# A change to a kernel

A Trainium2 kernel in Tile. Each change is traced through the code before it is run; then its result is given, and at the end why.

## The inputs

From the reference program:

~~~python
D_MODEL = 1024
BATCH = 1
SEQ = 1024
DEPTH = 1
N_HEADS_A = 4
HEAD_QK = 64
HEAD_V = 2 * HEAD_QK
ATTN_WIDTH = N_HEADS_A * HEAD_V
Q_BLOCK = 128
CONV_WIDTH = 512
CONV_KERNEL = 31
Q_COLS = N_HEADS_A * 2 * HEAD_QK
K_COLS = N_HEADS_A * 2 * HEAD_QK
V_COLS = ATTN_WIDTH
GLU_COLS = 2 * CONV_WIDTH
GATE_COLS = 2 * D_MODEL
IN_COLS = Q_COLS + K_COLS + V_COLS + GLU_COLS + GATE_COLS
D_FF = ((8 * D_MODEL + 3 * 256 - 1) // (3 * 256)) * 256
N_BUCKETS = 32
MAX_EXACT = 16
MAX_DISTANCE = 128
EPS = 1e-6
NEG_INF = -1e30
kernel_name = 'hybrid_diffattn_conformer_adaln_block'
_first_inputs = setup_inputs
_narrow_inputs = setup_inputs
~~~

The reference program's inputs, by name, type and shape:

~~~text
x: float32 [1, 1024, 1024]
c: float32 [1, 1024]
w_ada: float32 [1, 1024, 6144]
b_ada: float32 [1, 6144]
norm1_g: float32 [1, 1024]
norm2_g: float32 [1, 1024]
final_g: float32 [1024]
w_in: float32 [1, 1024, 4608]
lambda_q1: float32 [1, 64]
lambda_k1: float32 [1, 64]
lambda_q2: float32 [1, 64]
lambda_k2: float32 [1, 64]
rel_bias: float32 [32, 4]
attn_sub_g: float32 [1, 128]
w_o_attn: float32 [1, 512, 1024]
conv_w: float32 [1, 31, 512]
conv_b: float32 [1, 512]
conv_ln_g: float32 [1, 512]
conv_ln_b: float32 [1, 512]
w_o_conv: float32 [1, 512, 1024]
b_o_conv: float32 [1, 1024]
w_out: float32 [1, 1024, 1024]
w_ffn_in: float32 [1, 1024, 5632]
w_ffn_out: float32 [1, 2816, 1024]
~~~

## The kernel

This version passes the check below.

~~~python
import math
from contextlib import ExitStack
import concourse.bass as bass
import concourse.tile as tile
from concourse import mybir
from concourse.masks import make_identity
from concourse._compat import with_exitstack
F32 = mybir.dt.float32
F32R = mybir.dt.float32r
AF = mybir.ActivationFunctionType
ALU = mybir.AluOpType
AX = mybir.AxisListType
P = 128
S = 1024
D = 1024
KD = D // P
H = 4
DQ = 64
CONV = 31
NCV = 4
DFF = 2816
NFF = DFF // P
EPS = 1e-6
LAM_INIT = 0.8 - 0.6 * math.exp(0.0)
N_BUCKETS = 32
HB = 512
NSLOT = 32
NXS = 8
E2A = 500
NAD = 3
NWV = 2
NXB = 8
QC = 4
W1 = 4
W2 = 12
QL = 1
NCA = 1
CVB = 512
PLAN = ("F8 S7 F5 S6 F5 N7 N6 C4 S5 F4 T3,0,1 F2 C4 S4 F1 T3,2,3 N5 N4 F3 V3 C4 F3 T2,0,1 S3 F2 T2,2 S2 F2 N3 N2 V2 F3 T1,0,1 S1 F1 Z1 C4 "
        "S0 V1 F3 N1 N0 F3 T0,0 F3 V0 C6 F3 Z0")
AP = 7000
AP2 = 0
AO = 1
AO2 = 0
AW = 2
CN = 7
A_MAX = 2.0 ** 64 * (1.0 - 2.0 ** -24)
SQ_MAX = 2.0 ** 118 * (1.0 - 2.0 ** -20)
O_BADA = 0
O_N1G = 48
O_N2G = 56
O_FG = 64
O_CB = 72
O_LNG = 76
O_LNB = 80
O_BOC = 84
O_SUBG = 92
O_CW = 93
N_VEC = O_CW + NCV * CONV
@with_exitstack
def tile_hybrid_block(ctx: ExitStack, tc: tile.TileContext, xT, vecs, cvec, lamv, relb, bsel, bmask, jrev,
                      w_ada, w_v, w_in, w_oa, w_oc, w_out, w_fi, w_fo, outT):
    nc = tc.nc
    V, A, G = nc.vector, nc.scalar, nc.gpsimd
    class Ordered:
        chain = None
        def matmul(self, *args, **kw):
            return self.run(nc.tensor.matmul, *args, **kw)
        def transpose(self, *args, **kw):
            return self.run(nc.tensor.transpose, *args, **kw)
        def run(self, f, *args, **kw):
            return self.chain(f, *args, **kw) if self.chain else f(*args, **kw)
    T = Ordered()
    const = ctx.enter_context(tc.tile_pool(name="const", bufs=1))
    wp = ctx.enter_context(tc.tile_pool(name="wp", bufs=2))
    tp = ctx.enter_context(tc.tile_pool(name="tp", bufs=4))
    sp = ctx.enter_context(tc.tile_pool(name="sp", bufs=NSLOT))
    dp = ctx.enter_context(tc.tile_pool(name="dp", bufs=1, space=bass.MemoryType.DRAM))
    def slot(name, dt=F32):
        return sp.tile([P, S], dt, tag="s4", name=name)
    def t2(name, dt=F32):
        return tp.tile([P, HB], dt, tag="t2", name=name)
    def table(name, after):
        with tc.issue_after(after.ins):
            return A.preload_act_table_set(name)
    def ln_exp_table(after):
        return table("natural_log_exp_and_others", after)
    def hf_sl(hf):
        return slice(hf * HB, (hf + 1) * HB)
    def split_hi(dst, src, scale=1.0):
        return A.activation(dst, src, AF.Copy, scale=scale)
    def split(hi, lo, src):
        split_hi(hi, src)
        V.tensor_tensor(out=lo, in0=src, in1=hi.bitcast(F32), op=ALU.subtract)
    def modulate(hi, lo, tmp, x, rstd, scale, shift):
        V.scalar_tensor_tensor(out=tmp, in0=x, scalar=scale, in1=rstd, op0=ALU.mult, op1=ALU.mult)
        A.activation(hi, tmp, AF.Identity, bias=shift)
        V.scalar_tensor_tensor(out=lo, in0=tmp, scalar=shift, in1=hi.bitcast(F32), op0=ALU.add, op1=ALU.subtract)
    class Chain:
        last = None
        def __call__(self, f, *args, **kw):
            if self.last is None:
                self.last = f(*args, **kw)
            else:
                with tc.issue_after(self.last.ins):
                    self.last = f(*args, **kw)
            return self.last
    def load_w(src, n, name, eng=V):
        raw = wp.tile([P, D], F32, tag="wraw", name=f"wr_{name}")
        hi = wp.tile([P, D], F32R, tag="whi", name=f"wh_{name}")
        lo = wp.tile([P, D], F32R, tag="wlo", name=f"wl_{name}")
        nc.sync.dma_start(raw[:, :n], src)
        split_hi(hi[:, :n], raw[:, :n])
        eng.tensor_tensor(out=lo[:, :n], in0=raw[:, :n], in1=hi.bitcast(F32)[:, :n], op=ALU.subtract)
        return hi, lo
    def mm3(out, sh, sl, mh, ml, start, stop):
        T.matmul(out, sh, mh, start=start, stop=False)
        T.matmul(out, sh, ml, start=False, stop=False)
        T.matmul(out, sl, mh, start=False, stop=stop)
    def gemm_cols(ps, w, acts, cs):
        n = len(acts)
        for k, (ah, al) in enumerate(acts):
            ks = slice(k * P, (k + 1) * P)
            mm3(ps, w[0][:, ks], w[1][:, ks], ah[:, cs], al[:, cs], k == 0, k == n - 1)
    def gemm_half(ps, w, acts, hf):
        gemm_cols(ps, w, acts, hf_sl(hf))
    def sum_squares(st, m, src, n=KD, dve=False):
        sq = t2("sq")[:, 0:st.shape[-1]]
        if dve:
            last = V.tensor_tensor(out=sq, in0=src, in1=src, op=ALU.mult)
        else:
            last = A.activation(sq, src, AF.Square)
        if m == 0:
            sum_squares.acc = sq
        elif m < n - 1:
            V.tensor_tensor(out=sum_squares.acc, in0=sum_squares.acc, in1=sq, op=ALU.add)
        if m >= n - 2:
            T.matmul(st, ones, sq if m == n - 1 else sum_squares.acc, start=(m == n - 2), stop=(m == n - 1))
        return last
    def rstd_from(pss, scale, after=None):
        if after is not None:
            table("natural_log", after)
        rs = []
        for ps in pss:
            r = t2("rstd")[:, 0:ps.shape[-1]]
            rs.append(r)
            lns = A.activation(r, ps, AF.Ln, bias=eps, scale=scale)
        with tc.issue_after(lns.ins):
            for r in rs:
                A.activation(r, r, AF.Exp, scale=-0.5)
        return rs
    def col(g, k):
        return cols[:, g * KD + k:g * KD + k + 1]
    def ada_sum(g, k, ch, run=lambda f, *a, **kw: f(*a, **kw)):
        i = g * KD + k
        part = tp.tile([P, 1], F32, tag="part", name="part", bufs=4)
        for j, (acc, init) in enumerate(((col(g, k), bada[:, i:i + 1]), (part, 0.0))):
            js = hf_sl(j)
            run(V.tensor_tensor_reduce, out=ch[:, js], in0=ch[:, js], in1=crow[:, js], scale=1.0, scalar=init,
                                   op0=ALU.mult, op1=ALU.add, accum_out=acc)
        if g in (1, 4):
            og = (O_N1G if g == 1 else O_N2G) + k
            run(V.scalar_tensor_tensor, out=col(g, k), in0=col(g, k), scalar=part, in1=vec[:, og:og + 1], op0=ALU.add,
                                   op1=ALU.mult)
        else:
            run(V.tensor_tensor, out=col(g, k), in0=col(g, k), in1=part, op=ALU.add)
    ada_todo = [(g, k) for g in (2, 4, 3, 5) for k in range(KD)]
    def ada_step(pool, bufs, low):
        if ada_todo:
            g, k = ada_todo.pop(0)
            prio = tc.cur_priority
            tc.cur_priority = prio + low
            ch = pool.tile([P, D], F32, tag="ada1", name="ada1", bufs=bufs)
            nc.sync.dma_start(ch, w_ada[g, k])
            ada_sum(g, k, ch)
            tc.cur_priority = prio
    def conv_steps(p):
        cv.append(slot(f"cv{p}"))
        cw = O_CW + p * CONV
        for a in range(0, S, CVB):
            out = cv[p]
            V.tensor_scalar(out=out[:, a:a + CVB], in0=u[p][:, a:a + CVB], scalar1=vec[:, cw + CONV - 1:cw + CONV],
                            scalar2=vec[:, O_CB + p:O_CB + p + 1], op0=ALU.mult, op1=ALU.add)
            yield
            for s in range(1, CONV):
                lo = max(a, s)
                V.scalar_tensor_tensor(out=out[:, lo:a + CVB], in0=u[p][:, lo - s:a + CVB - s],
                                       scalar=vec[:, cw + CONV - 1 - s:cw + CONV - s], in1=out[:, lo:a + CVB],
                                       op0=ALU.mult, op1=ALU.add)
                yield
    def advance(steps, n):
        while n and steps:
            try:
                next(steps[0])
                n -= 1
            except StopIteration:
                steps.pop(0)
    convs = []
    vec = const.tile([P, N_VEC], F32, name="vec")
    nc.sync.dma_start(vec, vecs)
    ident = const.tile([P, P], F32, name="ident")
    ones = const.tile([P, P], F32, name="ones")
    G.memset(ones, 1.0)
    make_identity(nc, ident)
    eps = const.tile([P, 1], F32, name="eps")
    G.memset(eps, EPS)
    eps64 = const.tile([P, 1], F32, name="eps64")
    G.memset(eps64, EPS * 2.0 ** -64)
    heps = const.tile([P, 1], F32, name="heps")
    G.memset(heps, EPS * 2.0 ** -3)
    crow = const.tile([P, D], F32, name="crow")
    nc.sync.dma_start(crow[0:1, :], cvec)
    bada = const.tile([P, 6 * KD], F32, name="bada")
    V.tensor_copy(bada, vec[:, O_BADA:O_BADA + 6 * KD])
    for g in (1, 4):
        V.tensor_scalar(out=bada[:, g * KD:(g + 1) * KD], in0=bada[:, g * KD:(g + 1) * KD], scalar1=1.0, scalar2=None,
                        op0=ALU.add)
    cols = const.tile([P, 6 * KD], F32, name="cols")
    hhi = [slot(f"hhi{k}", F32R) for k in range(KD)]
    hlo = [slot(f"hlo{k}", F32R) for k in range(KD)]
    hacts = list(zip(hhi, hlo))
    vf = []
    aT = []
    u = []
    cv = []
    with tc.tile_pool(name="psS", bufs=2, space=bass.MemoryType.PSUM) as psS, \
            tc.tile_pool(name="psG", bufs=2, space=bass.MemoryType.PSUM) as psG, \
            tc.tile_pool(name="psT", bufs=2, space=bass.MemoryType.PSUM) as psT:
        def bankT(name):
            return psT.tile([P, HB], F32, tag="T", name=name)
        def bankG(name):
            return psG.tile([P, HB], F32, tag="G", name=name)
        def rms_stat(get, dve=False):
            ps = bankT("stat")
            for k in range(KD):
                sum_squares(ps, k, get(k), KD, dve and k % 2)
            return rstd_from([ps], 1.0 / D)[0]
        def make_h(k, hf, xf, rstd):
            hs = hf_sl(hf)
            modulate(hhi[k][:, hs], hlo[k][:, hs], xf, xf, rstd, col(1, k), col(0, k))
        def qk_tiles(h):
            return ([slot(f"qp{h}{j}", F32R) for j in range(2)], [slot(f"kd{h}{j}", F32R) for j in range(2)],
                    slot(f"kl{h}", F32R))
        def rows(j):
            return slice(j * DQ, (j + 1) * DQ)
        def evac_q(ps, qk, hf):
            hs = hf_sl(hf)
            for j in range(2):
                q = qk[0][j]
                split_hi(q[rows(j), hs], ps[rows(j)], -0.125)
                V.scalar_tensor_tensor(out=q[rows(1 - j), hs], in0=ps[rows(j)], scalar=-0.125,
                                       in1=q.bitcast(F32)[rows(j), hs], op0=ALU.mult, op1=ALU.subtract)
        def evac_k(ps, qk, hf):
            hs = hf_sl(hf)
            for j in range(2):
                kd = qk[1][j]
                split_hi(kd[rows(j), hs], ps[rows(j)])
                split_hi(kd[rows(1 - j), hs], ps[rows(j)])
                V.tensor_tensor(out=qk[2][rows(j), hs], in0=ps[rows(j)], in1=kd.bitcast(F32)[rows(j), hs],
                                op=ALU.subtract)
        def evac_v(ps, t):
            for h in range(H):
                split_hi(vf[h][:, t * P:(t + 1) * P], ps[:, h * P:(h + 1) * P])
        with tc.tile_pool(name="st", bufs=2) as st:
            def xtile(k, hf):
                t = st.tile([P, HB], F32, tag="xs", name=f"xs{k}", bufs=NXB)
                nc.sync.dma_start(t, xT[k][:, hf_sl(hf)])
                return t
            def ada_load(k):
                adas.append([])
                for g in range(2):
                    ch = st.tile([P, D], F32, tag="ada", name="adac", bufs=NAD)
                    nc.sync.dma_start(ch, w_ada[g, k])
                    adas[k].append(ch)
            def wv_load(k):
                wr = st.tile([P, D], F32, tag="wvr", name="wvr", bufs=NWV)
                nc.sync.dma_start(wr.rearrange("p (a n) -> p a n", a=2), w_v[k:k + 2].rearrange("a p n -> p a n"))
                return wr
            def wv_hi(k):
                wh = slot(f"wvh{k}", F32R)
                act(split_hi, wh, wvr[k // 2])
                wvh.extend([wh[:, 0:HB], wh[:, HB:S]])
                wvs.append(wh)
            def wv_lo(k):
                wl = slot(f"wvl{k}", F32R)
                pool(G.tensor_tensor, out=wl, in0=wvr[k // 2], in1=wvs[k // 2].bitcast(F32), op=ALU.subtract)
                wvl.extend([wl[:, 0:HB], wl[:, HB:S]])
            def wqk_load():
                for j in range(2):
                    raw = wp.tile([P, D], F32, tag="wraw", name="wqk")
                    nc.sync.dma_start(raw, w_in[j * H])
                    wqr.append(raw)
            def wqk_split(j):
                hi = wp.tile([P, D], F32R, tag="whi", name="wqkh")
                lo = wp.tile([P, D], F32R, tag="wlo", name="wqkl")
                act(split_hi, hi, wqr[j])
                pool(G.tensor_tensor, out=lo, in0=wqr[j], in1=hi.bitcast(F32), op=ALU.subtract)
                wqk.append((hi, lo))
            act, vec_, pool, pe = (Chain() for _ in range(4))
            adas, wvh, wvl, wvs, wvr, wqr, wqk, xs1 = [], [], [], [], [], [], [], []
            xs = [xtile(k, 0) for k in range(KD)]
            ada_load(0)
            wvr.append(wv_load(0))
            ada_load(1)
            act(A.preload_act_table_set, "silu_and_others")
            warm = bankT("warm")
            for _ in range(W1):
                pe(T.matmul, warm[:, 0:P], ones, ones, start=True, stop=True)
            bcs = [bankG("crow") for _ in range(2)]
            for j in range(2):
                pe(T.matmul, bcs[j], ones[0:1, :], crow[0:1, hf_sl(j)], start=True, stop=True)
            for _ in range(W2):
                pe(T.matmul, warm[:, 0:P], ones, ones, start=True, stop=True)
            ps = bankT("stat")
            sqs = []
            for k in range(KD):
                sq = t2("sq")
                sqs.append(sq)
                act(A.activation, sq, xs[k], AF.Square)
                if 0 < k < KD - 1:
                    vec_(V.tensor_tensor, out=sqs[0], in0=sqs[0], in1=sq, op=ALU.add)
                if k >= KD - 2:
                    pe(T.matmul, ps, ones, sqs[0] if k == KD - 2 else sq, start=(k == KD - 2), stop=(k == KD - 1))
            for j in range(2):
                act(A.activation, crow[:, hf_sl(j)], bcs[j], AF.Silu)
            act(A.preload_act_table_set, "natural_log_exp_and_others")
            r0 = t2("rstd")
            act(A.activation, r0, ps, AF.Ln, bias=eps, scale=1.0 / D)
            act(A.activation, r0, r0, AF.Exp, scale=-0.5)
            wv_hi(0)
            qk = qk_tiles(0)
            vps = [psS.tile([P, S], F32, tag="S", name="vacc") for _ in range(2)]
            gps = [bankG("g0q"), bankG("g0k")]
            hs = hf_sl(0)
            stat1 = []
            def xn(k):
                if k == 0:
                    vec_(V.tensor_tensor, out=xs[k], in0=xs[k], in1=r0, op=ALU.mult)
                elif k < KD:
                    pool(G.tensor_tensor, out=xs[k], in0=xs[k], in1=r0, op=ALU.mult)
            def lo0(k):
                vec_(V.tensor_tensor, out=hlo[k][:, hs], in0=xs[k], in1=hhi[k].bitcast(F32)[:, hs], op=ALU.subtract)
            for g in range(2):
                ada_sum(g, 0, adas[0][g], vec_)
            for k in range(3):
                xn(k)
            for k in range(KD):
                act(A.activation, xs[k], xs[k], AF.Identity, bias=col(0, k), scale=col(1, k))
                act(split_hi, hhi[k][:, hs], xs[k])
                if k == 0:
                    wv_lo(0)
                if k + 2 < KD:
                    ada_load(k + 2)
                if k % 2 == 0 and k + 2 < KD:
                    wvr.append(wv_load(k + 2))
                if k == QL - 1:
                    wqk_load()
                if k + 1 < KD:
                    ada_sum(0, k + 1, adas[k + 1][0], vec_)
                lo0(k)
                if k + 1 < KD:
                    ada_sum(1, k + 1, adas[k + 1][1], vec_)
                if k % 2 == 1 and k + 1 < KD:
                    wv_hi(k + 1)
                    wv_lo(k + 1)
                xn(k + 3)
                if QL <= k < QL + 2:
                    wqk_split(k - QL)
                for t in range(4):
                    tcs = slice(t * P, (t + 1) * P)
                    o = vps[t // 2][:, hf_sl(t % 2)]
                    T.matmul(o, hhi[k][:, tcs], wvh[k], start=(k == 0), stop=False)
                    T.matmul(o, hlo[k][:, tcs], wvh[k], start=False, stop=False)
                    T.matmul(o, hhi[k][:, tcs], wvl[k], start=False, stop=(k == KD - 1))
                for i in range((k - QC) * KD // (KD - QC), (k + 1 - QC) * KD // (KD - QC)) if k >= QC else ():
                    ks = slice(i * P, (i + 1) * P)
                    for j, w in enumerate(wqk):
                        mm3(gps[j], w[0][:, ks], w[1][:, ks], hhi[i][:, 0:HB], hlo[i][:, 0:HB], i == 0, i == KD - 1)
                xs1.append(xtile(k, 1))
            vf.extend(slot(f"vf{h}") for h in range(H))
            rstd1 = rms_stat(lambda k: xs1[k])
            for t in range(4):
                evac_v(vps[t // 2][:, hf_sl(t % 2)], t)
            evac_q(gps[0], qk, 0)
            evac_k(gps[1], qk, 0)
            for k in range(KD):
                make_h(k, 1, xs1[k], rstd1)
            gps = [bankG("g1q"), bankG("g1k")]
            vps = [psS.tile([P, S], F32, tag="S", name="vacc") for _ in range(2)]
            for k in range(KD):
                ks = slice(k * P, (k + 1) * P)
                for j, w in enumerate(wqk):
                    mm3(gps[j], w[0][:, ks], w[1][:, ks], hhi[k][:, HB:S], hlo[k][:, HB:S], k == 0, k == KD - 1)
                for t in range(4, 8):
                    tcs = slice(t * P, (t + 1) * P)
                    mm3(vps[t // 2 - 2][:, hf_sl(t % 2)], hhi[k][:, tcs], hlo[k][:, tcs], wvh[k], wvl[k],
                        k == 0, k == KD - 1)
            evac_q(gps[0], qk, 1)
            evac_k(gps[1], qk, 1)
            for t in range(4, 8):
                evac_v(vps[t // 2 - 2][:, hf_sl(t % 2)], t)
        ax = ctx.enter_context(ExitStack())
        wt = ax.enter_context(tc.tile_pool(name="wt", bufs=8))
        Bw = wt.tile([P, H, 2 * P], F32, name="Bw", tag="Bw", bufs=1)
        nlam = const.tile([P, 1], F32, name="nlam")
        g08 = const.tile([P, 1], F32, name="g08")
        lt = t2("lt")[:, 0:4 * DQ].rearrange("p (a n) -> p a n", a=4)
        nc.sync.dma_start(lt, lamv.partition_broadcast(P))
        le = tp.tile([P, 2], F32, tag="le", name="le", bufs=1)
        for j in range(2):
            V.tensor_tensor(out=lt[:, 2 * j, :], in0=lt[:, 2 * j, :], in1=lt[:, 2 * j + 1, :], op=ALU.mult)
            V.tensor_reduce(out=le[:, j:j + 1], in_=lt[:, 2 * j, :], axis=AX.X, op=ALU.add)
        A.activation(le, le, AF.Exp)
        V.tensor_tensor(out=nlam, in0=le[:, 0:1], in1=le[:, 1:2], op=ALU.subtract)
        V.tensor_scalar(out=nlam, in0=nlam, scalar1=LAM_INIT, scalar2=-1.0, op0=ALU.add, op1=ALU.mult)
        V.tensor_scalar(out=g08, in0=vec[:, O_SUBG:O_SUBG + 1], scalar1=(1.0 - LAM_INIT) * 2.0 ** -32, scalar2=None,
                        op0=ALU.mult)
        rb = tp.tile([N_BUCKETS, H], F32, tag="rb", name="rb", bufs=1)
        nc.sync.dma_start(rb, relb)
        bs = t2("bs")
        nc.sync.dma_start(bs[:N_BUCKETS, 0:384], bsel)
        bm = t2("bm")
        nc.sync.dma_start(bm[:H, 0:384], bmask)
        bps = bankT("bps")
        T.matmul(bps[:H, 0:384], rb, bs[:N_BUCKETS, 0:384], start=True, stop=True)
        V.tensor_tensor(out=bm[:H, 0:384], in0=bps[:H, 0:384], in1=bm[:H, 0:384], op=ALU.add)
        brow = dp.tile([H, 384], F32, name="brow")
        nc.sync.dma_start(brow, bm[:H, 0:384])
        jr = t2("jr")
        nc.sync.dma_start(jr[:, 0:P], jrev)
        for hp in range(0, H, 2):
            hk = t2("hk")
            for j in range(2):
                r0 = brow[hp + j:hp + j + 1, 0:256]
                nc.sync.dma_start(hk[:, j * 2 * P:(j + 1) * 2 * P],
                                  bass.AP(tensor=r0.tensor, offset=r0.offset, ap=[[1, P], [1, 2 * P]]))
            hps = bankT("hps")
            T.matmul(hps, jr[:, 0:P], hk, start=True, stop=True)
            V.tensor_copy(Bw[:, hp:hp + 2, :].rearrange("p a n -> p (a n)"), hps)
        def half_steps(w, hf, evac):
            ps = bankG("fill")
            for k in range(KD):
                ks = slice(k * P, (k + 1) * P)
                mm3(ps, w[0][:, ks], w[1][:, ks], hhi[k][:, hf_sl(hf)], hlo[k][:, hf_sl(hf)], k == 0, k == KD - 1)
                if k == KD - 1:
                    evac(ps, hf)
                yield
        def qk_steps(h, j, qk):
            w = load_w(w_in[j * H + h], D, f"qk{h}{j}")
            for hf in range(2):
                yield from half_steps(w, hf, lambda ps, hf: (evac_q, evac_k)[j](ps, qk, hf))
        def glu_steps(p):
            ws = [load_w(w_in[2 * H + NCV * i + p], D, f"gl{p}{i}") for i in range(2)]
            ut = slot(f"u{p}")
            u.append(ut)
            gt = wt.tile([P, S], F32, tag="gt", name=f"gt{p}", bufs=1)
            gts.append(gt)
            for w, t in zip(ws, (ut, gt)):
                for hf in range(2):
                    yield from half_steps(w, hf, lambda ps, hf: A.activation(t[:, hf_sl(hf)], ps, AF.Copy))
        gts = []
        def softmax_block(h, i, qk):
            n = (i + 1) * P
            qs = slice(i * P, (i + 1) * P)
            mn = tp.tile([P, 4], F32, tag="mn", name="mn", bufs=4)
            ls = tp.tile([P, 2], F32, tag="ls", name="ls", bufs=4)
            w0 = max(0, i - 1) * P
            bw = Bw[:, h, :] if i >= 1 else Bw[:, h, P:2 * P]
            def scores(j, ps):
                q, kd, kl = qk[0][j], qk[1][j], qk[2]
                for c0 in range(0, n, HB):
                    cs = slice(c0, min(n, c0 + HB))
                    T.matmul(ps[:, cs], q[:, qs], kd[:, cs], start=True, stop=False)
                    T.matmul(ps[:, cs], q[rows(j), qs], kl[rows(j), cs], start=False, stop=True)
            def softmax(j, ps, e):
                init = mn[:, 2 + j:3 + j] if i >= 2 else 3.0e38
                V.tensor_tensor_reduce(out=ps[:, w0:n], in0=ps[:, w0:n], in1=bw, scale=1.0, scalar=init,
                                       op0=ALU.add, op1=ALU.min, accum_out=mn[:, j:j + 1])
                return A.activation(e[:, :n], ps[:, :n], AF.Exp, bias=mn[:, j:j + 1], scale=-1.0,
                                    accum_out=ls[:, j:j + 1])
            if n <= HB:
                pt = psS.tile([P, S], F32, tag="S", name="sc")
                et = wt.tile([P, S], F32, tag="e", name="e", bufs=4)
                pss = [pt[:, hf_sl(j)] for j in range(2)]
                es = [et[:, hf_sl(j)] for j in range(2)]
                for j in range(2):
                    scores(j, pss[j])
                if i >= 2:
                    V.tensor_reduce(out=mn[:, 2:4], in_=pt.rearrange("p (j n) -> p j n", j=2)[:, :, 0:w0], axis=AX.X,
                                    op=ALU.min)
                for j in range(2):
                    softmax(j, pss[j], es[j])
            else:
                es = []
                for j in range(2):
                    ps = psS.tile([P, S], F32, tag="S", name="sc")
                    scores(j, ps)
                    V.tensor_reduce(out=mn[:, 2 + j:3 + j], in_=ps[:, 0:w0], axis=AX.X, op=ALU.min)
                    e = wt.tile([P, S], F32, tag="e", name="e", bufs=4)
                    softmax(j, ps, e)
                    es.append(e)
            return es, ls, n
        def weights(es, ls, n):
            V.reciprocal(ls, ls)
            if n >= E2A:
                V.tensor_tensor(out=ls[:, 1:2], in0=ls[:, 1:2], in1=nlam, op=ALU.mult)
                A.activation(es[1][:, :n], es[1][:, :n], AF.Copy, scale=ls[:, 1:2])
            else:
                V.tensor_scalar(out=es[1][:, :n], in0=es[1][:, :n], scalar1=ls[:, 1:2], scalar2=nlam, op0=ALU.mult,
                                op1=ALU.mult)
            V.scalar_tensor_tensor(out=es[0][:, :n], in0=es[0][:, :n], scalar=ls[:, 0:1], in1=es[1][:, :n],
                                   op0=ALU.mult, op1=ALU.add)
            return es[0]
        def turn(jp, t, ws):
            last = t == jp
            wps = bankT("wps")
            for kb in (2 * t, 2 * t + 1):
                for qi in range(2):
                    if kb > 2 * jp + qi:
                        continue
                    c0 = (kb - 2 * t) * 2 * P + qi * P
                    if last and kb == 2 * jp + 1:
                        c0 = 2 * P
                    T.transpose(wps[:, c0:c0 + P], ws[qi][:, kb * P:(kb + 1) * P], ident)
            n = 3 * P if last else 4 * P
            th = wt.tile([P, HB], F32R, tag="wt", name="wth")
            tl = wt.tile([P, HB], F32R, tag="wt", name="wtl")
            split(th[:, :n], tl[:, :n], wps[:, :n])
            return th, tl
        def av_pair(h, jp, tiles, vh, vl):
            av = bankT("av")
            nkb = 2 * jp + 2
            for kb in range(nkb):
                th, tl = tiles[kb // 2]
                ks = slice(kb * P, (kb + 1) * P)
                if kb == nkb - 1:
                    o, cs = av[:, P:2 * P], slice(2 * P, 3 * P)
                else:
                    o, cs = av[:, 0:2 * P], slice((kb % 2) * 2 * P, (kb % 2) * 2 * P + 2 * P)
                mm3(o, vh[:, ks], vl[:, ks], th[:, cs], tl[:, cs], kb == 0, kb == nkb - 1)
            V.tensor_scalar(out=aT[h][:, jp * 2 * P:(jp + 1) * 2 * P], in0=av[:, 0:2 * P], scalar1=A_MAX, scalar2=-A_MAX,
                            op0=ALU.min, op1=ALU.max)
        def a_norm(h, hf):
            hs = hf_sl(hf)
            af = aT[h][:, hs]
            sq = t2("asq")
            A.activation(sq, af, AF.Square, scale=2.0 ** -5)
            ps = bankT("astat")
            T.matmul(ps, ones, sq, start=True, stop=True)
            sc = 2.0 ** (10 - 7 - 64)
            r = t2("arstd")
            A.activation(r, ps, AF.Ln, bias=eps64, scale=sc)
            A.activation(r, r, AF.Exp, scale=-0.5)
            last = A.activation(sq, r, AF.Square)
            V.scalar_tensor_tensor(out=sq, in0=ps, scalar=heps, in1=sq, op0=ALU.add, op1=ALU.mult)
            A.activation(sq, sq, AF.Copy, bias=1.5, scale=-0.5 * sc)
            V.tensor_tensor(out=r, in0=r, in1=sq, op=ALU.mult)
            V.scalar_tensor_tensor(out=r, in0=ps, scalar=SQ_MAX, in1=r, op0=ALU.is_lt, op1=ALU.mult)
            V.scalar_tensor_tensor(out=af, in0=af, scalar=g08, in1=r, op0=ALU.mult, op1=ALU.mult)
            return last
        T.chain = Chain()
        for h in range(H):
            aT.append(slot(f"a{h}"))
            vh = slot(f"vh{h}", F32R)
            vl = slot(f"vl{h}", F32R)
            split(vh, vl, vf[h])
            nqk = None
            todo = [glu_steps(h)]
            if h < H - 1:
                nqk = qk_tiles(h + 1)
                todo.append(qk_steps(h + 1, 0, nqk))
            def fill(n):
                advance(todo, n)
            def conv(n):
                advance(convs, n)
            sm, wf, tw = {}, {}, {}
            def S_(i):
                sm[i] = softmax_block(h, i, qk)
            def N_(i):
                wf[i] = weights(*sm[i])
            def T_(jp, *ts):
                for t in ts:
                    tw.setdefault(jp, []).append(turn(jp, t, (wf[2 * jp], wf[2 * jp + 1])))
            def V_(jp):
                av_pair(h, jp, tw[jp], vh, vl)
            def Z_(hf):
                Z_.last = a_norm(h, hf)
            for st_ in PLAN.split():
                c, args = st_[0], [int(x) for x in st_[1:].split(",")]
                {"S": S_, "N": N_, "T": T_, "V": V_, "Z": Z_, "F": fill, "C": conv}[c](*args)
            fill(1000)
            with tc.issue_after(Z_.last.ins):
                sig = A.activation(gts[h], gts[h], AF.Sigmoid)
            if h < H - 1:
                ln_exp_table(sig)
            V.tensor_tensor(out=u[h], in0=u[h], in1=gts[h], op=ALU.mult)
            if h < NCA:
                convs.append(conv_steps(h))
            if h < H - 1:
                todo.append(qk_steps(h + 1, 1, nqk))
                fill(1000)
                qk = nqk
        T.chain = None
        ax.close()
    with tc.tile_pool(name="ps2", bufs=6, space=bass.MemoryType.PSUM) as ps2, \
            tc.tile_pool(name="ps3", bufs=2, space=bass.MemoryType.PSUM) as ps3, \
            tc.tile_pool(name="sx", bufs=NXS) as sx:
        def xslot(name, dt=F32):
            return sx.tile([P, S], dt, tag="x4", name=name)
        def bank(name):
            return ps2.tile([P, HB], F32, tag="B", name=name)
        def bank3(name):
            return ps3.tile([P, HB], F32, tag="C", name=name)
        aacts = []
        for h in range(H):
            th = slot(f"ah{h}", F32R)
            tl = slot(f"al{h}", F32R)
            split(th, tl, aT[h])
            aacts.append((th, tl))
        convs.extend(conv_steps(p) for p in range(NCA, NCV))
        prio = tc.cur_priority
        tc.cur_priority = prio + 6000
        advance(convs, 1000)
        tc.cur_priority = prio
        cacts = []
        def conv_norm():
            mus = []
            for hf in range(2):
                hs = hf_sl(hf)
                ps = bank3("mu")
                for p in range(NCV):
                    T.matmul(ps, ones, cv[p][:, hs], start=(p == 0), stop=(p == NCV - 1))
                mu = t2("mu")
                A.activation(mu, ps, AF.Copy, scale=1.0 / (NCV * P))
                mus.append(mu)
            pvs = []
            for hf in range(2):
                hs = hf_sl(hf)
                pv = bank3("var")
                for p in range(NCV):
                    cf = cv[p][:, hs]
                    V.tensor_tensor(out=cf, in0=cf, in1=mus[hf], op=ALU.subtract)
                    sq = t2("csq")
                    last = A.activation(sq, cf, AF.Square)
                    T.matmul(pv, ones, sq, start=(p == 0), stop=(p == NCV - 1))
                pvs.append(pv)
            rs = rstd_from(pvs, 1.0 / (NCV * P), last)
            for p in range(NCV):
                ch, cl = slot(f"cvh{p}", F32R), slot(f"cvl{p}", F32R)
                cacts.append((ch, cl))
                for hf in range(2):
                    cf = cv[p][:, hf_sl(hf)]
                    V.tensor_tensor(out=cf, in0=cf, in1=rs[hf], op=ALU.mult)
                A.activation(cv[p], cv[p], AF.Silu, bias=vec[:, O_LNB + p:O_LNB + p + 1],
                             scale=vec[:, O_LNG + p:O_LNG + p + 1])
                split(ch, cl, cv[p])
        GA = 2 * H + 2 * NCV
        y = []
        for m in range(KD):
            yf = xslot(f"y{m}")
            y.append(yf)
            wg = load_w(w_in[GA + m], D, f"ga{m}")
            for hf in range(2):
                ps = bank("ga")
                gemm_half(ps, wg, hacts, hf)
                A.activation(yf[:, hf_sl(hf)], ps, AF.Sigmoid)
            wo = load_w(w_oa[m], HB, f"oa{m}")
            for hf in range(2):
                ps = bank("oa")
                gemm_half(ps, wo, aacts, hf)
                V.tensor_tensor(out=yf[:, hf_sl(hf)], in0=ps, in1=yf[:, hf_sl(hf)], op=ALU.mult)
        sgcs = []
        for m in range(KD):
            if m == CN:
                conv_norm()
            wg = load_w(w_in[GA + KD + m], D, f"gc{m}")
            sg = slot(f"sgc{m}")
            sgcs.append(sg)
            for hf in range(2):
                ps = bank("gc")
                gemm_half(ps, wg, hacts, hf)
                A.activation(sg[:, hf_sl(hf)], ps, AF.Sigmoid)
        if CN == KD:
            conv_norm()
        for _ in range(AO2):
            ada_step(sx, 2, AP2)
        yacts = []
        for m in range(KD):
            wo = load_w(w_oc[m], HB, f"oc{m}")
            yh = slot(f"yh{m}", F32R)
            yl = slot(f"yl{m}", F32R)
            yacts.append((yh, yl))
            for _ in range(AO):
                ada_step(sx, 2, AP2)
            for hf in range(2):
                hs = hf_sl(hf)
                sg = sgcs[m][:, hs]
                ps = bank("oc")
                gemm_half(ps, wo, cacts, hf)
                V.scalar_tensor_tensor(out=sg, in0=ps, scalar=vec[:, O_BOC + m:O_BOC + m + 1],
                                       in1=sg, op0=ALU.add, op1=ALU.mult)
                V.tensor_tensor(out=sg, in0=y[m][:, hs], in1=sg, op=ALU.add)
                split(yh[:, hs], yl[:, hs], sg)
        x1 = [slot(f"x1_{m}") for m in range(KD)]
        h2hi = [slot(f"h2h{m}", F32R) for m in range(KD)]
        h2lo = [slot(f"h2l{m}", F32R) for m in range(KD)]
        for hf in range(2):
            hs = hf_sl(hf)
            st = bank3("st2")
            last = None
            for m in range(KD):
                nc.sync.dma_start(x1[m][:, hs], xT[m][:, hs])
                w = load_w(w_out[m], D, f"wo{hf}{m}")
                for _ in range(AW):
                    ada_step(sx, 2, AP2)
                ps = bank("wo")
                gemm_half(ps, w, yacts, hf)
                V.scalar_tensor_tensor(out=x1[m][:, hs], in0=ps, scalar=col(2, m), in1=x1[m][:, hs],
                                       op0=ALU.mult, op1=ALU.add)
                sqs = sum_squares(st, m, x1[m][:, hs])
                last = sqs if m == KD - 3 else last
            r = rstd_from([st], 1.0 / D, last)[0]
            for m in range(KD):
                lf = t2("h2f")
                V.tensor_tensor(out=lf, in0=x1[m][:, hs], in1=r, op=ALU.mult)
                A.activation(lf, lf, AF.Identity, bias=col(3, m), scale=col(4, m))
                split(h2hi[m][:, hs], h2lo[m][:, hs], lf)
        h2acts = [(h2hi[m], h2lo[m]) for m in range(KD)]
        GS = 4
        first = NFF % GS or GS
        groups = [list(range(first))] + [list(range(a, a + GS)) for a in range(first, NFF, GS)]
        for gi, grp in enumerate(groups):
            g_acts = []
            for f in grp:
                wg = load_w(w_fi[f], D, f"fg{f}")
                wu = load_w(w_fi[NFF + f], D, f"fu{f}")
                gh = slot(f"gh{f}", F32R)
                gl = slot(f"gl{f}", F32R)
                for hf in range(2):
                    hs = hf_sl(hf)
                    ada_step(sx, 2, AP2)
                    pg = bank("fg")
                    gemm_half(pg, wg, h2acts, hf)
                    sg = t2("fsg")
                    A.activation(sg, pg, AF.Silu)
                    pu = bank("fu")
                    gemm_half(pu, wu, h2acts, hf)
                    lf = t2("gf")
                    V.tensor_tensor(out=lf, in0=pu, in1=sg, op=ALU.mult)
                    split(gh[:, hs], gl[:, hs], lf)
                g_acts.append((gh, gl))
            n = len(grp)
            last = gi == len(groups) - 1
            if not last:
                for m in range(KD):
                    w = load_w(w_fo[m][:, grp[0] * P:(grp[0] + n) * P], n * P, f"fo{gi}{m}")
                    for hf in range(2):
                        hs = hf_sl(hf)
                        ps = bank("fo")
                        gemm_half(ps, w, g_acts, hf)
                        V.scalar_tensor_tensor(out=x1[m][:, hs], in0=ps, scalar=col(5, m), in1=x1[m][:, hs],
                                               op0=ALU.mult, op1=ALU.add)
            else:
                wl = []
                for q in range(0, KD, S // (n * P)):
                    nm = S // (n * P)
                    lo = slot("fol", F32R)
                    hi = slot("foh", F32R)
                    raw = wp.tile([P, D], F32, tag="wraw", name="for")
                    nc.sync.dma_start(raw.rearrange("p (m c) -> p m c", m=nm),
                                      w_fo[q:q + nm, :, grp[0] * P:(grp[0] + n) * P].rearrange("m p c -> p m c"))
                    split(hi, lo, raw)
                    for i in range(nm):
                        wl.append((hi[:, i * n * P:(i + 1) * n * P], lo[:, i * n * P:(i + 1) * n * P]))
                for hs in (slice(0, HB), slice(HB, HB + HB // 2), slice(HB + HB // 2, S)):
                    nt = hs.stop - hs.start
                    stf = bank3("stf")[:, 0:nt]
                    last_sq = None
                    for m in range(KD):
                        ps = bank("fo")[:, 0:nt]
                        gemm_cols(ps, wl[m], g_acts, hs)
                        V.scalar_tensor_tensor(out=x1[m][:, hs], in0=ps, scalar=col(5, m), in1=x1[m][:, hs],
                                               op0=ALU.mult, op1=ALU.add)
                        sqs = sum_squares(stf, m, x1[m][:, hs])
                        last_sq = sqs if m == KD - 3 else last_sq
                    r = rstd_from([stf], 1.0 / D, last_sq)[0]
                    prio = tc.cur_priority
                    tc.cur_priority = prio + 160
                    for m in range(KD):
                        V.scalar_tensor_tensor(out=x1[m][:, hs], in0=x1[m][:, hs], scalar=vec[:, O_FG + m:O_FG + m + 1],
                                               in1=r, op0=ALU.mult, op1=ALU.mult)
                        nc.sync.dma_start(outT[m][:, hs], x1[m][:, hs])
                    tc.cur_priority = prio
def _bias_consts():
    import numpy as np
    j = np.arange(384)
    dist = 255 - j
    n = np.maximum(dist, 0)
    large = 16 + (np.log(np.maximum(n, 1).astype(np.float32) / np.float32(16))
                  / np.float32(math.log(128 / 16)) * np.float32(16)).astype(np.int32)
    bucket = np.where(n < 16, n, np.minimum(large, N_BUCKETS - 1))
    sel = np.zeros((N_BUCKETS, 384), np.float32)
    for i in range(384):
        if dist[i] >= 0:
            sel[bucket[i], i] -= 1.0
            sel[N_BUCKETS - 1, i] += 1.0
    mask = np.where(dist < 0, np.float32(1e30), np.float32(0.0)).astype(np.float32)
    return sel, np.ascontiguousarray(np.broadcast_to(mask, (H, 384)))
def kernel(x, c, w_ada, b_ada, norm1_g, norm2_g, final_g, w_in, lambda_q1, lambda_k1, lambda_q2, lambda_k2,
           rel_bias, attn_sub_g, w_o_attn, conv_w, conv_b, conv_ln_g, conv_ln_b, w_o_conv, b_o_conv,
           w_out, w_ffn_in, w_ffn_out):
    import numpy as np
    import concourse.bacc as bacc
    from concourse.bass_utils import run_bass_kernel_spmd
    def slabs(w):
        k, n = w.shape
        return np.ascontiguousarray(np.transpose(w.reshape(k // P, P, n // P, P), (2, 1, 0, 3))).reshape(n // P, P, k)
    def vcol(v):
        return np.transpose(np.reshape(v, (-1, P)))
    asn = np.asarray
    x, c, w_ada, w_in = asn(x), asn(c), asn(w_ada), asn(w_in)
    xT = np.ascontiguousarray(np.transpose(x[0])).reshape(KD, P, S)
    cw = np.transpose(asn(conv_w)[0].reshape(CONV, NCV, P), (2, 1, 0)).reshape(P, NCV * CONV)
    vecs = np.ascontiguousarray(np.concatenate(
        [vcol(asn(b_ada)[0]), vcol(asn(norm1_g)[0]), vcol(asn(norm2_g)[0]), vcol(asn(final_g)), vcol(asn(conv_b)[0]),
         vcol(asn(conv_ln_g)[0]), vcol(asn(conv_ln_b)[0]), vcol(asn(b_o_conv)[0]), vcol(asn(attn_sub_g)[0]),
         cw], axis=1))
    lamv = np.ascontiguousarray(np.concatenate(
        [asn(lambda_q1)[0], asn(lambda_k1)[0], asn(lambda_q2)[0], asn(lambda_k2)[0]])).reshape(4, DQ)
    sel, mask = _bias_consts()
    wada = np.ascontiguousarray(np.transpose(w_ada[0])).reshape(6, KD, P, D)
    wv = np.ascontiguousarray(w_in[0][:, 1024:1536]).reshape(KD, P, HB)
    wi = slabs(np.concatenate([w_in[0][:, :1024], w_in[0][:, 1536:]], axis=1))
    named = [
        ("xT", xT), ("vecs", vecs), ("cvec", np.ascontiguousarray(c[0])), ("lamv", lamv), ("relb", np.ascontiguousarray(asn(rel_bias))),
        ("bsel", sel), ("bmask", mask), ("jrev", np.ascontiguousarray(np.eye(P, dtype=np.float32)[::-1])), ("w_ada", wada), ("w_v", wv), ("w_in", wi),
        ("w_oa", slabs(asn(w_o_attn)[0])), ("w_oc", slabs(asn(w_o_conv)[0])), ("w_out", slabs(asn(w_out)[0])),
        ("w_fi", slabs(asn(w_ffn_in)[0])), ("w_fo", slabs(asn(w_ffn_out)[0])),
    ]
    nc = bacc.Bacc("TRN2", target_bir_lowering=False, num_devices=1)
    arrays, args = {}, []
    for n, a in named:
        arrays[f"in_{n}"] = a
        args.append(nc.dram_tensor(f"in_{n}", a.shape, mybir.dt.from_np(a.dtype), kind="ExternalInput").ap())
    out = nc.dram_tensor("out_0_dram", (KD, P, S), F32, kind="ExternalOutput").ap()
    with tile.TileContext(nc) as tc:
        tile_hybrid_block(tc, *args, out)
    print("SCHED", tc.stats.sim_time_ns)
    r = run_bass_kernel_spmd(nc, [arrays], core_ids=[0])
    oT = r.results[0]["out_0_dram"]
    return np.ascontiguousarray(np.transpose(oT.reshape(D, S))).reshape(1, S, D)
~~~

## The check

Each version is built for the chip and then run in the instruction-level simulator with its race detector on. The run must end, and the outputs must be finite and agree with the reference within bounds. A version can fail by a data race, a semaphore race, a deadlock, NaN or inf, wrong values, a read of memory that it has not written, or a refusal by the build. The simulator fills memory that was never written with NaN and refuses most reads of bytes that still belong to an earlier tile. Tile gives a tile its slot at its first write; tiles of one tag take their slots in the order in which the code first writes them, while other ready work may be reordered; a deadlock over slots is found when the kernel is built.

## Change 1, to the kernel above

~~~diff
--- before.py
+++ after.py
@@ -42,8 +42,8 @@
 AP2 = 0
 AO = 1
 AO2 = 0
-AW = 2
-CN = 7
+AW = 1
+CN = 6
 A_MAX = 2.0 ** 64 * (1.0 - 2.0 ** -24)
 SQ_MAX = 2.0 ** 118 * (1.0 - 2.0 ** -20)
 O_BADA = 0
~~~

### Trace

1. The diff has one hunk with two constants. `AW = 2` becomes 1: the number of `ada_step(sx, 2, AP2)` calls per block of the `w_out` loop. It touches the `ada1` tag (2 buffers), the list `ada_todo` and columns of `cols`. `CN = 7` becomes 6: `conv_norm()` is written before `sgc6` instead of before `sgc7`. It touches tag `s4` (32 slots), tag `C` (2 banks) and `t2`.

2. CN first, slots of `s4`. Does the earlier `conv_norm` run out of slots? At m = 6 the live tiles are `hhi`/`hlo` (16), `cv` (4) and `sgc0..5` (6), 26 in all; `ah`/`al` end with the `oa` loop, `u` with the conv taps. Each p takes `cvh`, `cvl` and then lets `cv[p]` go after `split(ch, cl, cv[p])`: 28 then 27, 29 then 28, 30 then 29, 31 then 30. Then `sgc6` makes 31 and `sgc7` makes 32. The limit of 32 is met exactly. The old order was 27, 29/28, 30/29, 31/30, 32/31, then `sgc7` at 32. After m = 7 the 16 `hhi`/`hlo` slots free for `yh`/`yl`, so no cycle over slots arises.

3. CN, data and banks. `conv_norm` reads all `cv[p]`, written by `advance(convs, 1000)` before the `y` loop. `mu` takes both `C` banks, `var` takes them after the Copy reads each `mu`. These precede `st2`. `cacts` has four pairs before the `oc` loop. `if CN == KD` is false for 6, so it runs once. Each of the four `t2` slots serves `mu` twice, and `csq` and `rstd` follow: two `mu` plus rotating `csq` tiles, and `rs` two after the last subtraction. The move alters none of that order.

4. AW: who writes each `cols` column? `ada_todo` is `(g, k) for g in (2, 4, 3, 5) for k in range(KD)`, 32 entries; groups 0 and 1 are written in the first phase. `AO2 = 0` pops none. The `oc` loop with `AO = 1` pops 8, all of group 2, so `col(2, m)` is complete before the `w_out` loop.

5. `w_out` loop, hf = 0. `for _ in range(AW): ada_step(...)` now pops one per m: m = 0 pops (4,0), m = 3 pops (4,3), m = 7 pops (4,7). That totals 16 popped. With AW = 2 this half popped 16, covering groups 4 and 3.

6. Does something else write group 3 before its first read? Straight after the m loop of hf = 0 comes `A.activation(lf, lf, AF.Identity, bias=col(3, m), scale=col(4, m))`. `col(4, m)` is written. `col(3, m)` is `cols[:, 24+m:25+m]`. The only writers of `cols` are in `ada_sum`, through `accum_out=acc` and the final add; group 3 is popped only in hf = 1, by `ada_step` at m = 0..7. No memset or copy fills `cols`. The tile itself received its slot from earlier columns, so these bytes are its own but have never been written.

7. Could scheduling put the group 3 writes ahead of the read? The write of `col(3, 0)` is traced after the read, so Tile records a write-after-read dependence and holds the write until the read is done. `AP2 = 0` gives no priority change either, and priority cannot cross that dependence. The read at hf = 0 therefore always meets unwritten bytes. They sit in a `const` tile with one buffer, filled with NaN in the simulator; used as a bias they would make `lf`, then `h2hi`/`h2lo`, NaN.

8. Group 5, briefly. After hf = 1, 24 entries are popped. The first FFN group has `NFF % GS` = 22 % 4 = 2 blocks, each with two halves, so 4 pops: (5,0) to (5,3). The `fo` loop then reads `scalar=col(5, m)` for m = 0..7, so m = 4..7 are also read before being written. This comes later than the first fault.

9. The `ada1` tag: fewer steps per block only spread its loads, each tile ending in its own `ada_sum`. Nothing blocks there.

10. Weighing: the CN move fits in 32 slots and keeps its data order. The AW cut makes the hf = 0 activation read `cols[:, 24:32]` before any instruction writes it, on every schedule. The forecast is a failure by a read of never-written memory; NaN would be the consequence of that same read, and the second case on group 5 is met later.

Verdict before the run: it reads memory that it has not written, or goes out of bounds (chance of passing: 2 in 100).

### Result

The version read memory that it had not written, or went out of bounds.

~~~text
RuntimeError: Attempt to read data for sbuf tensor cols_90 (id: 14) accessed memory that's uninitialized
~~~

## Trying a fix

Steps 5 and 6 already found this fault. The message names `cols`, the tile `cols_90`: with `AW = 1` and `AO = 1` only 16 entries are popped before `bias=col(3, m)`, which needs 24. Step 8's `col(5, m)` has the same shortage; `AO = 2` supplies both and keeps `AW = 1`.

~~~diff
--- before.py
+++ after.py
@@ -41,5 +41,5 @@
 AP = 7000
 AP2 = 0
-AO = 1
+AO = 2
 AO2 = 0
 AW = 1
~~~

The `oc` loop now pops 16 entries, groups 2 and 4; the `w_out` loop pops group 3 in its first half and group 5 in its second. All 32 are traced before their readers. `ada1` keeps two buffers, so space is unchanged. What remains is `CN = 6`, which fills `s4` to exactly 32 slots, and the denser `ada1` loads in the `oc` loop; each of those tiles ends in its own sum. A pass is likely. Chance of passing: 92 in 100.

The patched version passed the check.

The pass confirms that 24 pops before `bias=col(3, m)` and 32 before the first `fo` loop are enough, and that `CN = 6` holds beside them; the patched version was not run on a chip. This is a cure. It keeps `AW = 1` and `CN = 6` and gives up the one step per `oc` block that `AO = 1` set. `AO2 = 8` with `AO = 1` would be another place; no run tested it.

## Why change 1 failed

The rule that decides the case is that memory must be written before it is read; it comes from the check. Tile keeps the traced order of a read and a later write to the same bytes, so no schedule could supply the value. Before the change, `AW = 2` took groups 4 and 3 in `hf = 0` and group 5 in `hf = 1`.

A chip would be harmed too (not run): by the code, the shift of the second norm would be whatever those bytes held, so `h2hi` and `h2lo` would be wrong in the first half.

The trace in hindsight. The forecast was right; steps 5, 6 and 7 decided it. Step 3 is false in "Each of the four `t2` slots serves `mu` twice": `conv_norm` makes two `mu` tiles in all, one per `hf`, each taking one slot. Step 3 is also inexact in giving all of `cv[p]` to `advance(convs, 1000)`: the `C` entries of `PLAN` advance `cv[0]` by up to 22 steps in each of heads 1 to 3, 66 for its 62, so that call writes only `cv[1]` to `cv[3]`. All four are still written before `conv_norm`, and the verdict rests on neither sentence.

The slot counts of step 2 recount correctly, and the pass with `CN = 6` kept settles that doubt. The second fault in step 8 also recounts: 24 popped plus 4 leaves `col(5, 4)` to `col(5, 7)` unwritten at the first `fo` loop. The patched version does not have it, since `AO = 2` brings the pops to 16 after the `oc` loop, 24 after `hf = 0` and 32 by the end of `hf = 1`.

To carry over. When a constant sets how many entries of a deferred work list are issued per loop trip, count the pops up to each reader and check that the entry it reads has been popped by then; Tile orders a write traced after a read behind it.
